# Attention, product-key experts, mLSTM, cross-attention, MLP and pooled-window mixing layers

A Trainium2 kernel in Tile, and a series of changes to it. Each change is traced through the code, then its result is given.

The kernel keeps 512 rows as four `X[t]` tiles of 128 by 1024 and runs a chain of layers over them. `wload` brings weights in through `raw` and splits them into `wh` and `wl`, and `mm3` issues three matmuls per product on the tensor engine into PSUM. Layers that contract over features read a transposed copy (`H2`, `XT`) that `to_T` builds with tensor-engine transposes and split copies. `later` puts such a transpose on the list `pend`, and `flush` issues it at a chosen point, for instance in `tm_stage` before the odd `evac`, and in `fm_first` between the pass over columns 0 to 255 and the pass over 256 to 511. Tile derives the semaphores and slot waits from the order of the code, so the place of a `flush` decides what a reader sees.

## The inputs

The reference program's inputs, by name, type and shape:

~~~text
x: float32 [1, 512, 1024]
c: float32 [1, 1024]
ctx: float32 [1, 256, 1024]
c_ctx: float32 [1024]
w_mod: float32 [1, 1024, 6144]
b_mod: float32 [1, 6144]
norm1_g: float32 [1, 1024]
norm2_g: float32 [1, 1024]
w_in: float32 [1, 1024, 4352]
attn_sink: float32 [1, 8]
conv_w: float32 [1, 3, 512]
w_attn_out: float32 [1, 512, 1024]
w_conv_out: float32 [1, 512, 1024]
w_mix_out: float32 [1, 1024, 1024]
peer_w_q: float32 [1, 1024, 2048]
peer_sub_keys: float32 [1, 8, 2, 128, 128]
peer_u: float32 [1, 16384, 1024]
peer_v: float32 [1, 16384, 1024]
final_g: float32 [1024]
mem_2: float32 [1, 256, 1024]
mlstm_w_in_2: float32 [1, 1024, 3080]
mlstm_gate_b_2: float32 [1, 8]
mlstm_conv_w_2: float32 [1, 4, 1024]
mlstm_norm_g_2: float32 [1, 1024]
mlstm_w_out_2: float32 [1, 1024, 1024]
pool_w_2: float32 [1, 4, 256, 256]
pool_scale_2: float32 [1, 1024]
mem_w_kv_2: float32 [1024, 2048]
xattn_wq_2: float32 [2, 1024, 1024]
xattn_wo_2: float32 [2, 1024, 1024]
mlp_w1_2: float32 [2, 1024, 4096]
mlp_b1_2: float32 [2, 4096]
mlp_w2_2: float32 [2, 4096, 1024]
mlp_b2_2: float32 [2, 1024]
ln_g_2: float32 [2, 3, 1024]
ln_b_2: float32 [2, 3, 1024]
~~~

## The kernel

This version passes the check below. Parts that the changes do not touch are left out, as marked.

~~~python
import math
from contextlib import ExitStack
import numpy as np
import concourse.bass as bass
import concourse.tile as tile
from concourse import mybir
from concourse.masks import make_identity
F32 = mybir.dt.float32
F32R = mybir.dt.float32r
BF16 = mybir.dt.bfloat16
F16 = mybir.dt.float16
I32 = mybir.dt.int32
U32 = mybir.dt.uint32
AF = mybir.ActivationFunctionType
ALU = mybir.AluOpType
AX = mybir.AxisListType
PSUM = bass.MemoryType.PSUM
P = 128
T = 512
NT = 4
D = 1024
KT = 8
NEG = -1.0e30
EPS = 1e-6
LN_EPS = 1e-5
ALPHA = 4.0 ** 0.25
class Net:
    def __init__(self, tc, ins, out, dbg=None):
        self.tc, self.nc, self.i, self.out = tc, tc.nc, ins, out
        self.dbg = dbg or {}
        self.pend = []
    def pool(self, name, side="left", bufs=1):
        return self.tc.tile_pool(name=name, bufs=bufs, side=side, reuse_waits="tile")
    def psum(self, name, bufs):
        return self.tc.tile_pool(name=name, bufs=bufs, space=PSUM, reuse_waits="tile")
    def open_ps(self, order="tac"):
        self.ps_es = ExitStack()
        for x in order:
            setattr(self, "ps" + x, self.ps_es.enter_context(self.psum("ps" + x, 4 if x == "a" else 2)))
    def other(self, n):
        return self.psc if n else self.pst
    def split(self, h, l, src):
        self.nc.scalar.copy(h, src)
        self.nc.vector.tensor_sub(l, src, h.bitcast(F32))
    def wload(self, src, pool=None):
        n, wp = src.shape[-1], pool or self.wp
        raw = self.rawp.tile([P, 2048], F32, tag="raw", name="raw")
        self.nc.sync.dma_start(raw[:, :n], src)
        parts = []
        for j in range(0, n, 1024):
            wh = wp.tile([P, 1024], F32R, tag="wh", name="wh")
            wl = wp.tile([P, 1024], F32R, tag="wl", name="wl")
            m = min(1024, n - j)
            self.split(wh[:, :m], wl[:, :m], raw[:, j : j + m])
            parts.append((wh, wl))
        return parts
    def mm3(self, ps, a, b, start, stop):
        mm = self.nc.tensor.matmul
        mm(ps, a[0], b[0], start=start, stop=False)
        mm(ps, a[0], b[1], start=False, stop=False)
        mm(ps, a[1], b[0], start=False, stop=stop)
    def fm(self, ps, halves, ft, X, cols=slice(0, T), nk=8, width=256):
        kk = 1024 // width
        for k in range(nk):
            wh, wl = halves[k // kk]
            s = slice((k % kk) * width + ft * P, (k % kk) * width + (ft + 1) * P)
            self.mm3(ps, (wh[:, s], wl[:, s]), (X[0][:, k, cols], X[1][:, k, cols]), k == 0, k == nk - 1)
# ... lines 68 to 77 left out
    def to_T(self, x, X, t, npart=P):
        nc = self.nc
        for b in range(2):
            ps = self.pst.tile([P, 512], F32, tag="t", name="psT")
            for j in range(4):
                k = 4 * b + j
                nc.tensor.transpose(ps[:, j * P : (j + 1) * P], x[:, k * P : (k + 1) * P], self.ident)
            v = ps.rearrange("p (k t) -> p k t", k=4)
            s = slice(t * P, (t + 1) * P)
            self.split(X[0][:, 4 * b : 4 * b + 4, s], X[1][:, 4 * b : 4 * b + 4, s], v)
    def later(self, *a):
        self.pend.append(a)
    def flush(self):
        for a in self.pend:
            self.to_T(*a)
        self.pend = []
    def rsqrt(self, v, scale, eps, name):
        nc, n = self.nc, v.shape[-1]
        a, b, y, w = (self.sm.tile([P, n], F32, tag=f"rs{z}_{n}", name=f"{name}{z}", bufs=6 if z == 2 else 3) for z in range(4))
# ... lines 97 to 110 left out
    def rms(self, x, tmp):
        ss = self.sm.tile([P, 1], F32, tag="rms_ss", name="rms_ss")
        self.nc.scalar.activation(tmp, x, AF.Square, scale=1.0 / 32.0, accum_out=ss)
        return self.rsqrt(ss, 1.0, EPS, "rms")
    def dump(self, name, ap, dst=None):
        if name in self.dbg:
            d = self.dbg[name] if dst is None else dst(self.dbg[name])
            self.nc.sync.dma_start(d, ap)
    def dump_T(self, name, X, nk=KT, n=T):
        if name in self.dbg:
            with self.pool("dbgp", side="right") as dp:
                for k in range(nk):
                    s = dp.tile([P, n], F32, tag="d", name="d")
                    self.nc.vector.tensor_add(s, X[0][:, k, :].bitcast(F32), X[1][:, k, :].bitcast(F32))
                    self.nc.sync.dma_start(self.dbg[name][k * P : (k + 1) * P, :], s)
    def tm_stage(self, X, wsrc, evac, side, nwp=2):
        with self.pool("wx", side=side, bufs=8 - 2 * nwp) as wx:
            w = [self.wload(wsrc[c], wx if c >= nwp else None) for c in range(4)]
            for t in range(NT):
                for half in range(2):
                    ps = self.psa.tile([P, 512], F32, tag="a", name=f"tm{t}")
                    for c in range(2):
                        self.tm(ps[:, c * 256 : (c + 1) * 256], w[2 * half + c], X, t)
                    if half == 1:
                        self.flush()
                    evac(t, half, ps)
    def build(self, upto="z"):
        with ExitStack() as es:
# ... lines 139 to 143 left out
            self.dramp = es.enter_context(tc.tile_pool(name="dram", bufs=1, space=bass.MemoryType.DRAM))
            self.ident = self.cp.tile([P, P], F32, name="ident")
            make_identity(nc, self.ident)
            self.kvd = self.dramp.tile([4, P, 1024], F32, name="kvd")
# ... lines 148 to 160 left out
            self.ps_es.close()
    def gemv(self, raw, j, row, dst, junk):
        self.nc.vector.scalar_tensor_tensor(
            junk, raw[:, j * D : (j + 1) * D], 1.0, row, op0=ALU.mult, op1=ALU.mult, accum_out=dst
        )
    def row(self, dst, cols):
        for b in range(2):
            ps = self.psc.tile([P, 512], F32, tag="c", name="psrow")
# ... lines 169 to 174 left out
    def front(self):
        tc, nc, i, cp = self.tc, self.nc, self.i, self.cp
        left = ExitStack()
        modb = cp.tile([P, 32], F32, name="modb")
        mod = self.mod = cp.tile([P, 32], F32, name="mod")
        n2c = self.n2c = cp.tile([P, 8], F32, name="n2c")
        acol = cp.tile([P, 8], F32, name="acol")
        n1c = cp.tile([P, 8], F32, name="n1c")
        b1c = cp.tile([P, 8], F32, name="b1c")
        scc = cp.tile([P, 2, 8], F32, name="scc")
        crow = cp.tile([P, D], F32, tag="crow", name="crow")
        rope = cp.tile([P, 2, NT, 32], F32, name="rope")
        sink = cp.tile([P, 8], F32, name="sink")
        convw = cp.tile([P, 12], F32, name="convw")
        nsink = cp.tile([P, 8], F32, name="nsink")
        identb = cp.tile([P, P], BF16, name="identb")
        masks = cp.tile([P, 2, P], BF16, name="masks")
# ... lines 192 to 203 left out
        H = [actp.tile([P, KT, T], F32R, name=f"h{j}") for j in range(2)]
        HC = None
        attn_es = ExitStack()
        self.attn_in = attn_es.enter_context(self.pool("attn_in", side="right"))
        V = [self.attn_in.tile([P, 6, P], F32R, name=f"v{j}") for j in range(2)]
        KC = [self.attn_in.tile([P, 2, 256], F32R, name="kch"), self.attn_in.tile([P, 256], F32R, name="kcl")]
        K = [self.attn_in.tile([P, 2, T], F32R, name="kh"), self.attn_in.tile([P, T], F32R, name="kl")]
        Q = self.attn_in.tile([P, 2, 4, T], F32R, name="q")
        HALF = (slice(0, 64), slice(64, P))
# ... lines 213 to 218 left out
        with self.pool("start", side="right") as sp, self.pool("start2", side="right", bufs=2) as sp2, \
                ExitStack() as s3_es:
            cc = sp.tile([P, KT, 2], F32, name="cc")
            brow = sp.tile([2, D], F32, tag="rowb", name="brow")
            mrow = sp.tile([2, D], F32, name="mrow")
            ccrow = sp.tile([P, D], F32, tag="rowa", name="ccrow")
            sel2 = sp.tile([2, 2, P], F32, name="sel2")
            junk = sp.tile([P, D], BF16, name="junk")
            MT = [sp.tile([P, KT, 256], F32R, tag=f"mt{j}", name=f"mt{j}") for j in range(2)]
# ... lines 228 to 241 left out
            for m in range(2):
                xt = sp2.tile([P, D], F32, tag="xt", name="memt", bufs=4)
# ... lines 244 to 248 left out
            gv = [self.psa.tile([P, 512], F32, tag="a", name=f"gv{b}") for b in range(2)]
            def mem_kv(c, pool, tag):
                w = self.wload(i["mem_w_kv"][c])
                ps = pool.tile([P, 512], F32, tag=tag, name="pskv")
# ... lines 253 to 258 left out
                kv = sp2.tile([P, 512], F32, tag="kv", name="kv")
# ... lines 260 to 262 left out
            for c in range(4):
                raw = wmp.tile([P, 2048], F32, tag="wm", name="wm")
# ... lines 265 to 269 left out
                raw = wmp.tile([P, 2048], F32, tag="wm", name="wm")
# ... lines 271 to 275 left out
            for t in range(NT):
                xt = sp2.tile([P, D], F32, tag="xt", name="xt", bufs=4)
# ... lines 278 to 287 left out
            HC = [sp.tile([P, KT, 256], F32R, tag=f"mt{j}", name=f"hc{j}") for j in range(2)]
            rows = {}
            def mkrows(z):
                rows[z] = a, b = [sp.tile([P, D], F32, tag="row" + nm, name="row" + nm) for nm in "ab"]
                self.row(a, scc[:, z])
                for h in range(2):
                    hs = slice(h * 512, (h + 1) * 512)
                    ps = self.psc.tile([P, 512], F32, tag="c", name="psrow1")
# ... lines 296 to 298 left out
            for t in range(6):
                if t == 4:
                    mkrows(1)
                if t >= 4:
                    xt = sp2.tile([P, D], F32, tag="xt", name="xt", bufs=4)
# ... lines 304 to 307 left out
                y = sp3.tile([P, D], F32, tag="xn", name="xn", bufs=1)
# ... lines 309 to 319 left out
            def do_rope(src, n, t, dst):
# ... lines 321 to 328 left out
                t1 = sp3.tile([P, 512], F32, tag="rt1", name="rt1")
                t2 = sp3.tile([P, 512], F32, tag="rt2", name="rt2")
# ... lines 331 to 337 left out
            for t in range(NT):
                ps = self.psa.tile([P, 512], F32, tag="a", name="pskv2")
                self.tm(ps[:, :256], w2, H, t)
                self.split(V[0][:, t], V[1][:, t], ps[:, P:256])
                kr = sp3.tile([P, 512], F32, tag="qr", name="kr")
                do_rope(ps[:, :P], 2, t, kr[:, :P])
                pt = self.psc.tile([P, 512], F32, tag="c", name="pskT")
# ... lines 345 to 347 left out
            pt = self.psc.tile([P, 512], F32, tag="c", name="pskcT")
            for m in range(2):
                ps = self.psa.tile([P, 512], F32, tag="a", name="pskc")
                self.tm(ps[:, :256], w2, HC, m)
                self.split(V[0][:, 4 + m], V[1][:, 4 + m], ps[:, P:256])
                kr = sp3.tile([P, 512], F32, tag="qr", name="kcr")
# ... lines 354 to 357 left out
            for t in range(NT):
                ps = self.psa.tile([P, 512], F32, tag="a", name="psq")
                for c in range(2):
                    self.tm(ps[:, c * 256 : (c + 1) * 256], w[c], H, t)
                qr = sp3.tile([P, 512], F32, tag="qr", name="qr")
                do_rope(ps, 8, t, qr)
                pt = self.psc.tile([P, 512], F32, tag="c", name="psqT")
# ... lines 365 to 375 left out
        Z = [actp2.tile([P, 4, T], F32R, name=f"z{j}") for j in range(2)]
        A = [actp2.tile([P, 4, T], F32R, name=f"at{j}") for j in range(2)]
        with self.pool("att", side="right", bufs=2) as ap, self.psum("ps_s", 2) as ps_s, \
                self.psum("ps_o", 1) as ps_o, self.psum("ps_m", 1) as ps_m:
            def conv_tile(w, c, j):
# ... lines 381 to 383 left out
                for n in range(3):
                    ps[n] = ps_m.tile([P, 512], F32, tag="m", name=f"cv{n}")
                    self.fm(ps[n], w[n], j, H)
                    if n == 0:
                        sb[0] = ap.tile([P, T], F32, tag="cg", name="cg", bufs=1)
                        nc.scalar.copy(sb[0], ps[0])
                    if n == 1:
                        m = ap.tile([P, T + 2], F32, tag="cm", name="cm")
# ... lines 392 to 394 left out
                        a = ap.tile([P, T], F32, tag="ca", name="ca")
# ... lines 396 to 411 left out
            def scores(n, kv):
                loc = [b for b in (n - 1, n, n + 1) if 0 <= b < NT]
                nk = 256 + P * len(loc)
                qs = slice(n * P, (n + 1) * P)
                ptiles = []
                for g in range(4):
                    ps = ps_s.tile([P, 1024], F32, tag="s", name="ps_s")
                    lo = 512 - P * len(loc)
                    ks = slice(loc[0] * P, (loc[-1] + 1) * P)
                    own = HALF[kv]
                    mm = nc.tensor.matmul
                    mm(ps[:, lo:512], Q[:, kv, g, qs], K[0][:, kv, ks], start=True, stop=False)
                    mm(ps[:, 512:768], Q[:, kv, g, qs], KC[0][:, kv], start=True, stop=False)
                    if n:
                        mm(ps[:, lo : lo + P], identb, masks[:, 0], start=False, stop=False)
                    if n < NT - 1:
                        mm(ps[:, 512 - P : 512], identb, masks[:, 1], start=False, stop=False)
                    mm(ps[:, lo:512], Q[own, kv, g, qs], K[1][own, ks], start=False, stop=True)
                    mm(ps[:, 512:768], Q[own, kv, g, qs], KC[1][own], start=False, stop=True)
                    ps = ps[:, lo : 768]
                    hd = kv * 4 + g
                    sm = lambda nm: self.sm.tile([P, 1], F32, tag=nm, name=nm)
                    mx, nm, es_, zs, rz = sm("mx"), sm("nm"), sm("es"), sm("zs"), sm("rz")
                    nc.vector.reduce_max(mx, ps, axis=AX.X)
                    nc.vector.tensor_scalar(nm, mx, -0.125, nsink[:, hd : hd + 1], op0=ALU.mult, op1=ALU.min)
                    p = ap.tile([P, 640], F32, tag=f"p{g}", name="p")
                    nc.scalar.activation(p[:, :nk], ps, AF.Exp, bias=nm, scale=0.125, accum_out=zs)
                    nc.scalar.activation(es_, sink[:, hd : hd + 1], AF.Exp, bias=nm)
                    nc.vector.tensor_add(zs, zs, es_)
                    nc.vector.reciprocal(rz, zs)
                    nc.vector.tensor_scalar_mul(p[:, :nk], p[:, :nk], rz)
                    ptiles.append(p)
                return ptiles
            def values(n, kv, ptiles):
# ... lines 446 to 448 left out
                po = ps_o.tile([P, 512], F32, tag="o", name="po")
                blocks = loc + [4, 5]
                for x, b in enumerate(blocks):
                    pt = ps_m.tile([P, 512], F32, tag="pt", name="pt", bufs=2)
# ... lines 453 to 456 left out
                    PT = [ap.tile([P, 512], F32R, tag=f"pt{j}", name=f"pt{j}") for j in range(2)]
# ... lines 458 to 463 left out
            for x, u in enumerate(units):
                pts, nxt = nxt, scores(*units[x + 1]) if x + 1 < len(units) else None
                if x in (0, 2, 4):
                    next(filler, None)
                values(*u, pts)
            next(filler, None)
# ... lines 470 to 473 left out
        M = [right.enter_context(self.pool("merged", side="right")).tile([P, KT, T], F32R, name="mg0")]
        M.append(right.enter_context(self.pool("merged2", side="right")).tile([P, KT, T], F32R, name="mg1"))
        self.open_ps("atc")
        with self.pool("mtmp", side="right", bufs=2) as mp:
            for c in range(4):
                wga, wgv = self.wload(i["w_in"][9 + c]), self.wload(i["w_in"][13 + c])
                wac = self.wload(i["w_ac"][c])
                for j in range(2):
                    f = 2 * c + j
                    t = []
                    for w, act, half in ((wga, A, 0), (wgv, Z, 1)):
                        pg = self.psa.tile([P, 512], F32, tag="a", name="pg")
                        self.fm(pg, w, j, H)
                        sg = mp.tile([P, T], F32, tag=f"sg{half}", name="sg")
                        nc.scalar.activation(sg, pg, AF.Sigmoid)
                        py = self.other(half).tile([P, 512], F32, tag="tc"[half], name="py")
# ... lines 490 to 494 left out
                for pc in range(8 + 4 * c, 12 + 4 * c):
                    raw = self.rawp.tile([P, 2048], F32, tag="raw", name="raw")
                    nc.sync.dma_start(raw, i["w_mod2"][pc - 8])
                    for j in range(2):
                        f = 2 * pc + j
                        junk = mp.tile([P, D], BF16, tag="junk", name="junk", bufs=1)
# ... lines 501 to 505 left out
        X1 = self.X = [res.tile([P, D], F32, name=f"x_{t}") for t in range(NT)]
        self.hh_es = ExitStack()
        xp = self.hh_es.enter_context(self.pool("h2b"))
        H2 = self.H2 = [xp.tile([P, KT, T], F32R, name=f"h2{j}") for j in range(2)]
        self.mix_es = ExitStack()
        mp = self.mix_es.enter_context(self.pool("mix2", bufs=2))
        with self.pool("mix", side="right") as rp:
            a2, g1 = rp.tile([P, D], F32, name="a2row"), rp.tile([P, D], F32, name="g1row")
            b2 = rp.tile([P, D], F32, name="b2row")
# ... lines 515 to 519 left out
            G2 = self.G2 = cp.tile([P, D], F32, tag="crow", name="g2row")
# ... lines 521 to 523 left out
            def evac(t, half, ps):
                cs = slice(half * 512, half * 512 + 512)
                tmp = mp.tile([P, D], F32, tag="y", name="mixy")
                nc.vector.tensor_mul(tmp[:, :512], ps, g1[:, cs])
                nc.vector.tensor_add(X1[t][:, cs], X1[t][:, cs], tmp[:, :512])
                if half == 1:
                    y = mp.tile([P, D], F32, tag="y", name="xn")
                    r = self.rms(X1[t], y)
                    nc.vector.scalar_tensor_tensor(y, X1[t], r, a2, op0=ALU.mult, op1=ALU.mult)
                    nc.vector.tensor_add(y, y, b2)
                    self.later(y, H2, t)
            self.tm_stage(M, i["w_mix"], evac, "right", nwp=3)
        right.close()
        if "x1" in self.dbg:
            for t in range(NT):
                self.nc.sync.dma_start(self.dbg["x1"][t * P : (t + 1) * P], X1[t])
        self.dump_T("h2", H2)
    def peer(self):
        tc, nc, i = self.tc, self.nc, self.i
        actd = self.dramp.tile([64, P, 1024], F32, name="actd")
        gd = self.dramp.tile([32, P, 2048], F32, name="gd")
# ... lines 545 to 550 left out
        VAL = rp.tile([P, NT, 16, 16], F32, name="val")
        IDX = rp.tile([P, NT, 16, 16], U32, name="idx")
        GT = rp.tile([P, 4, T], F16, name="gt")
        iota_n = rp.tile([P, P, 8], F16, name="iota_n")
        iota16 = rp.tile([P, 16], F32, name="iota16")
# ... lines 556 to 560 left out
        def top(hp):
            for t in range(NT):
                ts_ = slice(t * P, (t + 1) * P)
                sc2 = scp.tile([P, P], F32, tag="sc2", name="sc2")
                self.top16(VAL[:, t, hp], IDX[:, t, hp], scs[hp][:, ts_], sc2)
        with self.pool("qk", side="right", bufs=2) as qp, self.pool("keys", side="right") as kp:
            keys = []
            for b in range(2):
                raw = self.rawp.tile([P, 2048], F32, tag="raw", name="raw")
# ... lines 570 to 572 left out
                kh = kp.tile([P, 1024], F32R, name=f"kh{b}")
                kl = kp.tile([P, 1024], F32R, name=f"kl{b}")
                self.split(kh, kl, kraw[:, b * 1024 : (b + 1) * 1024])
                keys.append((kh, kl))
            first = self.fm_first([self.wload(i["w_pq"][c]) for c in range(2)], H2)
            self.mix_es.close()
            def score(hp, q):
                pss = self.psc.tile([P, 512], F32, tag="c", name="pss")
                kh, kl = keys[hp // 8]
                ks = slice((hp % 8) * P, (hp % 8 + 1) * P)
                self.mm3(pss, (kh[:, ks], kl[:, ks]), q, True, True)
                sf = qp.tile([P, T], F32, tag="sf", name="sf")
                nc.scalar.copy(sf, pss)
                pss = self.pst.tile([P, 512], F32, tag="t", name="psst")
                for t in range(NT):
                    ts_ = slice(t * P, (t + 1) * P)
                    nc.tensor.transpose(pss[:, ts_], sf[:, ts_], self.ident)
                sc = scp.tile([P, T], F32, tag="sc", name="sc", bufs=LAG + 2)
                nc.scalar.copy(sc, pss)
                scs.append(sc)
                if hp >= LAG:
                    top(hp - LAG)
            last = None
            for hp in range(16):
# ... lines 597 to 601 left out
                else:
                    pq = self.psa.tile([P, 512], F32, tag="a", name="pq")
                    self.fm(pq, w, j, H2)
                q = [qp.tile([P, T], F32R, tag=f"q{z}", name=f"pq{z}") for z in range(2)]
# ... lines 606 to 614 left out
        for c in range(64):
            w = self.wload(i["peer_u"][c])
            a = uact.tile([P, 1024], F32, tag="act", name="act")
            for j in range(2):
                ps = self.psa.tile([P, 512], F32, tag="a", name="psu")
# ... lines 620 to 631 left out
        right.close()
        self.hh_es.close()
        self.ps_es.close()
        self.va_es = ua
        self.xt_es = ExitStack()
        with self.psum("ps_v", 1) as ps_v, self.pool("v1", side="right", bufs=2) as v2:
            po = [[ps_v.tile([P, 512], F32, name=f"po{t}{h}") for h in range(2)] for t in range(NT)]
            def part(t, ga, w, first, last):
                ts_ = slice(t * P, (t + 1) * P)
                mm = nc.tensor.matmul
                for x, (st, mvs) in enumerate(((0, (0, 1)), (1, (0,)))):
                    for mv in mvs:
                        for h in range(2):
                            mm(po[t][h], ga[st][:, ts_], w[mv][:, h * 512 : (h + 1) * 512],
                               start=first and x == 0 and mv == 0, stop=last and x == 1)
            late = []
            for b in range(16):
                g = v2.tile([P, 32, P], F32, tag="g", name="g")
                nc.sync.dma_start(g, gd[:, :, b * P : (b + 1) * P].rearrange("c p f -> p c f"))
                for c in range(4 * b, 4 * b + 4):
                    a = v2.tile([P, 1024], F32, tag="a", name="va", bufs=4)
                    nc.sync.dma_start(a, actd[c])
                    w = self.wload(i["peer_v"][:, c * 2048 : (c + 1) * 2048])
                    for j in range(2):
                        m = v2.tile([P, T], F32, tag="m", name="m")
# ... lines 657 to 662 left out
                        ga = [v2.tile([P, T], F32R, tag=f"ga{z}", name=f"ga{z}", bufs=6) for z in range(2)]
                        self.split(ga[0], ga[1], m)
                        if c < 61:
                            for t in range(NT):
                                part(t, ga, w[j], c == 0 and j == 0, False)
                        else:
                            late.append((ga, w[j]))
            fg = v2.tile([P, D], F32, tag="a", name="fg", bufs=4)
            nc.sync.dma_start(fg, i["final_g"].partition_broadcast(P))
            for t in range(NT):
                for x, (ga, w) in enumerate(late):
                    part(t, ga, w, False, x == len(late) - 1)
                for h in range(2):
                    cs = slice(h * 512, h * 512 + 512)
                    y = v2.tile([P, T], F32, tag="m", name="vy")
                    nc.vector.tensor_mul(y, po[t][h], self.G2[:, cs])
                    nc.vector.tensor_add(X[t][:, cs], X[t][:, cs], y)
                self.dump("x2", X[t], lambda d: d[t * P : (t + 1) * P])
                junk = v2.tile([P, D], F32, tag="a", name="junk", bufs=4)
                r = self.rms(X[t], junk)
                nc.vector.scalar_tensor_tensor(X[t], X[t], r, fg, op0=ALU.mult, op1=ALU.mult)
                self.dump("b1", X[t], lambda d: d[t * P : (t + 1) * P])
        lnp = self.lnp = self.res_es.enter_context(self.pool("lnrows"))
        self.xsums = [None] * NT
        self.lng = lnp.tile([P, D], F32, name="lng")
        self.lnb = lnp.tile([P, D], F32, name="lnb")
        ua.close()
        xtp = self.xt_es.enter_context(self.pool("xt"))
        XT = self.XT = [xtp.tile([P, KT, T], F32R, name=f"xt{j}") for j in range(2)]
        self.open_ps()
        for t in range(NT):
            self.later(X[t], XT, t)
            if t == 1:
                self.flush()
    def top16(self, v, x, s, s2):
        dv = self.nc.vector
        dv.max(v[:, 0:8], s)
        dv.max_index(x[:, 0:8], v[:, 0:8], s)
        dv.match_replace(s2, v[:, 0:8], s, -3.0e38)
        dv.max(v[:, 8:16], s2)
        dv.max_index(x[:, 8:16], v[:, 8:16], s2)
    def routing(self, VAL, IDX, GT, iota_n, iota16, u1, u2, gd):
        nc = self.nc
        for t in range(NT):
            BEST = u1.tile([P, 8, 16], F32, tag="best", name="best")
            POS = u1.tile([P, 8, 16], U32, tag="pos", name="pos")
            fi = u1.tile([P, 16, 16], F32, tag="fi", name="fi")
            nc.vector.tensor_copy(fi, IDX[:, t])
            for hh in range(4):
                cand = u1.tile([P, 2, 16, 16], F32, tag="cand", name="cand")
                cand2 = u1.tile([P, 256], F32, tag="cand2", name="cand2")
# ... lines 714 to 722 left out
            G = u1.tile([P, 8, 16], F32, tag="g16", name="g16")
            nc.vector.tensor_sub(G, BEST, BEST[:, :, 0:1].to_broadcast([P, 8, 16]))
            nc.scalar.activation(G, G, AF.Exp)
            zs = u1.tile([P, 8], F32, tag="zs", name="gzs")
# ... lines 727 to 730 left out
            J = []
            for z in range(2):
                pz = u1.tile([P, P], U32, tag="pz", name="pz")
# ... lines 734 to 737 left out
                pf = u1.tile([P, P], F32, tag="pf", name="pf")
                nc.vector.tensor_copy(pf, pz)
                jz = u1.tile([P, P], F32, tag=f"j{z}", name="jz")
                for hf in range(2):
                    eq = u1.tile([P, 64, 16], F32, tag="eq", name="eq")
# ... lines 743 to 753 left out
            pt = self.pst.tile([P, 512], F32, tag="t", name="pjt")
# ... lines 755 to 758 left out
            r = u1.tile([P, P], F32, tag="r", name="r")
# ... lines 760 to 763 left out
            for c in range(8):
                gs = u2.tile([P, P, 16], F32, tag="gs", name="gs")
                for b in range(2):
                    t0 = t * P + c * 16 + b * 8
                    bc = lambda z: GT[:, z, None, t0 : t0 + 8].to_broadcast([P, P, 8])
                    oh = [u2.tile([P, P, 8], F16, tag=f"oh{z}", name="oh") for z in range(4)]
# ... lines 770 to 773 left out
                    for q in range(2):
                        pg = self.psc.tile([P, 512], F32, tag="c", name="pg")
# ... lines 776 to 788 left out
    def new_xt(self, side):
        es = ExitStack()
        xp = es.enter_context(self.pool("xt", side=side))
        return es, [xp.tile([P, KT, T], F32R, name=f"xt{j}") for j in range(2)]
    def ln_rows(self, l, n):
        self.nc.sync.dma_start(self.lng, self.i["ln_g"][3 * l + n].partition_broadcast(P))
        self.nc.sync.dma_start(self.lnb, self.i["ln_b"][3 * l + n].partition_broadcast(P))
    def residual(self, t, half, y, alpha=ALPHA):
        x = self.X[t][:, half * 512 : half * 512 + 512]
        if half == 0:
            self.xsum = self.sm.tile([P, 2], F32, tag="xsum", name="xsum", bufs=6)
            self.xsums[t] = self.xsum
        self.nc.vector.scalar_tensor_tensor(
            x, x, alpha, y, op0=ALU.mult, op1=ALU.add, accum_out=self.xsums[t][:, half : half + 1]
        )
    def ln(self, t, XT, name=None):
        nc, x, xs = self.nc, self.X[t], self.xsums[t]
        nm = self.sm.tile([P, 1], F32, tag="lnm", name="lnm")
        nc.vector.tensor_scalar(nm, xs[:, 0:1], xs[:, 1:2], -1.0 / D, op0=ALU.add, op1=ALU.mult)
        junk = self.lnp.tile([P, D], BF16, tag="lnj", name="lnj")
        ss = self.sm.tile([P, 1], F32, tag="lnss", name="lnss")
        nc.scalar.activation(junk, x, AF.Square, bias=nm, accum_out=ss)
        y = self.cp.tile([P, D], F32, tag="crow", name="lny")
        nc.vector.scalar_tensor_tensor(y, x, nm, self.lng, op0=ALU.add, op1=ALU.mult)
        r = self.rsqrt(ss, 1.0 / D, LN_EPS, "ln")
        nc.vector.scalar_tensor_tensor(x, y, r, self.lnb, op0=ALU.mult, op1=ALU.add)
        if name:
            self.dump(name, x, lambda d: d[t * P : (t + 1) * P])
        if XT is not None:
            self.later(x, XT, t)
    def fm_first(self, ws, X):
        pss = []
        for cols in (slice(0, 256), slice(256, 512)):
            n = 0
            for w in ws:
                for j in range(2):
                    if cols.start == 0:
                        pss.append(self.psa.tile([P, 512], F32, tag="a", name="psf"))
                    self.fm(pss[n][:, cols], w, j, X, cols=cols)
                    n += 1
            self.flush()
        return pss
    def mlstm(self):
        tc, nc, i, XT = self.tc, self.nc, self.i, self.XT
        vd = self.dramp.tile([4, P, 1024], F32, name="vd")
        right = ExitStack()
        vp = right.enter_context(self.pool("mv", side="right"))
        sel = vp.tile([4, 4, P], F32R, name="sel")
        ones = vp.tile([P, 2], F32R, name="ones")
        PC = vp.tile([P, 14 * 4], F32, name="pc")
        NA = [vp.tile([4, T], F32R, name=f"na{z}") for z in range(2)]
        cmask = vp.tile([P, NT, P], BF16, name="cmask")
        identb = vp.tile([P, P], BF16, name="identb2")
        qkp = right.enter_context(self.pool("mqk", side="right"))
        QK = [qkp.tile([P, KT, T], F32R, name=f"mqk{j}") for j in range(2)]
# ... lines 844 to 847 left out
        sel0 = self.lnp.tile([4, 4, P], F32, tag="lnj", name="sel0")
# ... lines 849 to 852 left out
        onef = self.sm.tile([P, 2], F32, tag="onef", name="onef")
        nc.gpsimd.memset(onef, 1.0)
        nc.scalar.copy(ones, onef)
        cw, ngc, gb = (vp.tile([P, n], F32, name=nm) for n, nm in ((32, "mcw"), (8, "mng"), (1, "mgb")))
# ... lines 857 to 859 left out
        with self.pool("min", side="left", bufs=2) as mp, ExitStack() as rows_es:
            rw = rows_es.enter_context(self.pool("mrow", side="right"))
            def conv(ps, f):
                m = mp.tile([P, T + 3], F32, tag="m", name="m", bufs=4)
                a = mp.tile([P, T], F32, tag="a", name="a")
                nc.vector.memset(m[:, 0:3], 0.0)
                nc.scalar.copy(m[:, 3:], ps)
                w = cw[:, 4 * f : 4 * f + 4]
                nc.vector.tensor_scalar_mul(a, m[:, 3:], w[:, 3:4])
                for z in range(3):
                    nc.vector.scalar_tensor_tensor(a, m[:, z : z + T], w[:, z : z + 1], a, op0=ALU.mult, op1=ALU.add)
                nc.scalar.activation(a, a, AF.Silu)
                self.split(QK[0][:, f], QK[1][:, f], a)
            pss = self.fm_first([self.wload(i["ml_in"][c]) for c in range(2)], XT)
            for f in range(4):
                conv(pss[f], f)
            wg = self.wload(i["ml_gate"])
            pg = self.psc.tile([P, 512], F32, tag="c", name="pgate")
            for k in range(KT):
                s = slice(k * 64, (k + 1) * 64)
                self.mm3(pg[:64], (wg[0][0][:, s], wg[0][1][:, s]), (XT[0][:, k], XT[1][:, k]), k == 0, k == 7)
            row = lambda nm, n=T: rw.tile([4, n], F32, name=nm)
# ... lines 882 to 894 left out
            R = rw.tile([4, 14, P], F32, name="R")
            init = row("init", 8)
            nc.vector.memset(init, 0.0)
            A = row("A")
# ... lines 899 to 913 left out
            for c in range(2, 4):
                w = self.wload(i["ml_in"][c])
                for j in range(2):
                    ps = self.psa.tile([P, 512], F32, tag="a", name="psqk")
                    self.fm(ps, w, j, XT)
                    conv(ps, 2 * c + j)
            for c in range(4):
                w = self.wload(i["ml_in"][4 + c])
                for t2 in range(2):
                    ps = self.psa.tile([P, 512], F32, tag="a", name="psv")
                    for t in range(2):
                        self.tm(ps[:, t * 256 : (t + 1) * 256], w, XT, 2 * t2 + t)
                    v = mp.tile([P, T], F32, tag="v", name="v")
                    nc.scalar.copy(v, ps)
                    nc.sync.dma_start(vd[c][:, t2 * T : (t2 + 1) * T], v)
                if c == 0:
                    pc = self.psc.tile([P, 512], F32, tag="c", name="pcols")
# ... lines 931 to 936 left out
        HN = [hn.tile([P, D], F32, name=f"hn{t}") for t in range(NT)]
        with self.pool("mcore", side="left", bufs=2) as mp:
            og = []
            for h in range(4):
                V = self.wload(vd[h])[0]
                pe = [self.pst.tile([P, 512], F32, tag="t", name=f"pe{z}") for z in range(2)]
# ... lines 943 to 946 left out
                W = []
                for J in range(NT):
                    n = T - J * P
                    ps = self.psa.tile([P, 512], F32, tag="a", name="psS")
# ... lines 951 to 953 left out
                    e = mp.tile([P, T], F32, tag="e", name="e")
# ... lines 955 to 961 left out
                    w = [mp.tile([P, n], F32R, tag=f"w{J}{z}", name=f"w{J}{z}", bufs=1) for z in range(2)]
                    self.split(w[0], w[1], e[:, :n])
                    W.append(w)
                dens, ss = (self.sm.tile([P, 4], F32, tag=nm, name=nm) for nm in ("den", "hss"))
                for I in range(NT):
                    ps = self.psa.tile([P, 512], F32, tag="a", name="psn")
# ... lines 968 to 985 left out
                    junk = mp.tile([P, 256], F32, tag="hj", name="hj", bufs=1)
# ... lines 987 to 991 left out
                w = self.wload(i["ml_in"][8 + h])
                og.append(self.wp.tile([P, 1024], F32R, tag="wh" if h % 2 else "wl", name="og"))
                for j in range(2):
                    f = 2 * h + j
                    ps = self.psc.tile([P, 512], F32, tag="c", name="pso")
                    self.fm(ps, w, j, XT)
                    a = og[h][:, j * T : (j + 1) * T].bitcast(F32)
                    nc.scalar.activation(a, ps, AF.Sigmoid)
                    nc.vector.tensor_scalar_mul(a, a, ngc[:, f : f + 1])
        right.close()
        yp = ExitStack()
        ypp = yp.enter_context(self.pool("my", side="right"))
        Y = [ypp.tile([P, KT, T], F32R, name=f"my{j}") for j in range(2)]
        with self.pool("myt", side="right", bufs=2) as mp:
            for t in range(NT):
                ts_ = slice(t * P, (t + 1) * P)
                for b in range(2):
                    ps = self.psc.tile([P, 512], F32, tag="c", name="psyT")
# ... lines 1010 to 1012 left out
                    y = mp.tile([P, 4, P], F32, tag="y", name="y")
# ... lines 1014 to 1024 left out
        def evac(t, half, ps):
            self.residual(t, half, ps)
            if half:
                self.ln(t, XT, "L0a")
# ... lines 1029 to 1031 left out
    def xattn(self, l):
# ... lines 1033 to 1035 left out
        O = [oe.enter_context(self.pool(f"xo{j}", side=other)).tile([P, KT, T], F32R, name=f"xo{j}") for j in range(2)]
        with self.pool("xa", side=other, bufs=2) as xp, self.pool("xa4", side=other, bufs=4) as xp4:
            pq = self.fm_first([self.wload(i["xq"][4 * l + c]) for c in range(2)], XT)
            for h in range(4):
                if h >= 2:
                    w = self.wload(i["xq"][4 * l + h])
                    pq += [self.psa.tile([P, 512], F32, tag="a", name="pxq") for _ in range(2)]
                    for j in range(2):
                        self.fm(pq[2 * h + j], w, j, XT)
                Q = [xp.tile([P, 2, T], F32R, tag=f"q{z}", name=f"xq{z}") for z in range(2)]
# ... lines 1046 to 1048 left out
                for tp in range(2):
                    ps = self.pst.tile([P, 512], F32, tag="t", name="pxs")
# ... lines 1051 to 1056 left out
                    sm = lambda nm: self.sm.tile([P, 2], F32, tag=nm, name=nm)
# ... lines 1058 to 1060 left out
                    p = xp4.tile([P, 2, 256], F32, tag="p", name="xp", bufs=3)
# ... lines 1062 to 1065 left out
                    pt = self.psc.tile([P, 512], F32, tag="c", name="pxt")
# ... lines 1067 to 1071 left out
                    PT = [xp4.tile([P, 512], F32R, tag=f"pt{z}", name=f"xpt{z}", bufs=2) for z in range(2)]
                    self.split(PT[0], PT[1], pt)
                    po = self.psc.tile([P, 512], F32, tag="c", name="pxo")
# ... lines 1075 to 1085 left out
        def evac(t, half, ps):
            self.residual(t, half, ps)
            if half:
                self.ln(t, XT2, f"L{l}b")
# ... lines 1090 to 1092 left out
    def mlp(self, l):
# ... lines 1094 to 1096 left out
        XN = None
        xe = None
        nxt = l == 1 and None
        X = self.X
        with self.pool("mlpc", side=other) as cp, self.pool("mlp", side=other, bufs=2) as mp:
            b1 = cp.tile([P, 32], F32, name="b1")
            b2 = cp.tile([P, D], F32, name="b2")
            nc.sync.dma_start(b1, i["b1"][l])
            nc.sync.dma_start(b2, i["b2"][l].partition_broadcast(P))
            self.ln_rows(l, 2)
            def layer1(g):
                ws = [self.wload(i["w1"][16 * l + 2 * g + c]) for c in range(2)]
                if g == 0:
                    pss = self.fm_first(ws, XT)
                Hg = [mp.tile([P, 4, T], F32R, tag=f"hg{z}", name=f"hg{z}") for z in range(2)]
                for f in range(4):
                    if g == 0:
                        ps = pss[f]
                    else:
                        ps = self.psa.tile([P, 512], F32, tag="a", name="ps1")
                        self.fm(ps, ws[f // 2], f % 2, XT)
                    r = mp.tile([P, T], F32, tag="r", name="r")
                    r2 = mp.tile([P, T], F32, tag="r2", name="r2")
                    nc.scalar.activation(r, ps, AF.Relu, bias=b1[:, 4 * g + f : 4 * g + f + 1])
                    nc.scalar.activation(r2, r, AF.Square)
                    self.split(Hg[0][:, f], Hg[1][:, f], r2)
                return Hg
            def layer2(g, Hg):
                ws = []
                for z in range(2):
                    ws += self.wload(i["w2"][8 * l + g][:, 2048 * z : 2048 * z + 2048])
                for t in range(NT):
                    for half in range(2):
                        ps = self.other(half).tile([P, 512], F32, tag="tc"[half], name="ps2")
                        for c in range(2):
                            self.tm(ps[:, c * 256 : (c + 1) * 256], [ws[2 * half + c]], Hg, t, nk=4)
                        cs = slice(half * 512, half * 512 + 512)
                        if g == 7:
                            self.residual(t, half, ps, 1.0)
                        else:
                            nc.vector.tensor_add(X[t][:, cs], X[t][:, cs], ps)
                    if g == 7:
                        self.ln(t, None, f"L{l}c")
            Hg = layer1(0)
            for t in range(NT):
                nc.vector.scalar_tensor_tensor(X[t], X[t], ALPHA, b2, op0=ALU.mult, op1=ALU.add)
            for g in range(8):
                nx = layer1(g + 1) if g < 7 else None
                layer2(g, Hg)
                Hg = nx
        self.xt_es.close()
    def poolmix(self):
        nc, i = self.nc, self.i
        X = self.X
        self.side = "left"
        with self.pool("pm", side="right") as pp, self.pool("pm2", side="right", bufs=2) as p2:
            band = pp.tile([P, 4 * 272], F32R, name="band")
            bf = p2.tile([P, 4 * 272], F32, tag="bf", name="bf")
            nc.sync.dma_start(bf, i["pm_band"])
            nc.scalar.copy(band, bf)
            rc = pp.tile([P, 4, P], F32, name="rc")
            nc.sync.dma_start(rc, i["pm_rc"])
            scale = pp.tile([P, D], F32, name="pms")
            nc.sync.dma_start(scale, i["pool_scale"].partition_broadcast(P))
            raw = self.rawp.tile([P, 2048], F32, tag="raw", name="raw")
            nc.sync.dma_start(raw, i["pool_w"])
            w = []
            for z in range(2):
# ... lines 1165 to 1169 left out
                wh = self.wp.tile([P, 1024], F32R, tag="wh", name="wh")
                wl = self.wp.tile([P, 1024], F32R, tag="wl", name="wl")
                self.split(wh, wl, r)
                w.append((wh, wl))
            self.xt_es, XT = self.new_xt("left")
            self.ln_rows(1, 0)
            xss = []
            def window(t):
                xs = [p2.tile([P, D], F32R, tag=f"xs{z}", name=f"xs{z}") for z in range(2)]
                xss.append(xs)
                self.split(xs[0], xs[1], X[t])
                Df = [p2.tile([P, KT, P], F32R, tag=f"df{z}", name=f"df{z}") for z in range(2)]
                for b in range(2):
                    ps = self.psc.tile([P, 512], F32, tag="c", name="psd")
                    for j in range(4):
                        k = 4 * b + j
                        g = 272 * (k // 2)
                        m = band[:, g : g + P] if t == 0 else band[:, g + P : g + 2 * P]
                        o = ps[:, j * P : (j + 1) * P]
                        ks = slice(k * P, (k + 1) * P)
                        nc.tensor.matmul(o, xs[0][:, ks], m, start=True, stop=False)
                        nc.tensor.matmul(o, xs[1][:, ks], m, start=False, stop=t == 0)
                        if t:
                            for z in range(2):
                                nc.tensor.matmul(o[:, :16], xss[t - 1][z][:, ks], band[:, g + 2 * P : g + 272],
                                                 start=False, stop=z == 1)
                    src = ps.rearrange("p (k t) -> p k t", k=4)
                    if t == 0:
                        d = p2.tile([P, 2, 2, P], F32, tag="d", name="d")
                        nc.vector.tensor_mul(d, ps.rearrange("p (g k t) -> p g k t", g=2, k=2),
                                             rc[:, 2 * b : 2 * b + 2, None].to_broadcast([P, 2, 2, P]))
                        src = d.rearrange("p g k t -> p (g k) t")
                    self.split(Df[0][:, 4 * b : 4 * b + 4], Df[1][:, 4 * b : 4 * b + 4], src)
                return Df
            nxt = window(0)
            for t in range(NT):
                Df, nxt = nxt, window(t + 1) if t < 3 else None
                pss = []
                for half in range(2):
                    ps = self.psa.tile([P, 512], F32, tag="a", name="psy")
                    for g2 in range(2):
                        g = 2 * half + g2
                        for kk in range(2):
                            s = slice((g2 * 2 + kk) * 256, (g2 * 2 + kk + 1) * 256)
                            self.mm3(ps[:, g2 * 256 : (g2 + 1) * 256], (Df[0][:, 2 * g + kk], Df[1][:, 2 * g + kk]),
                                     (w[half][0][:, s], w[half][1][:, s]), kk == 0, kk == 1)
                    pss.append(ps)
                self.flush()
                for half in range(2):
                    self.residual(t, half, pss[half])
                self.ln(t, XT, "L1a")
        self.XT = XT
def prep(a):
# ... lines 1223 to 1228 left out
    def cols(v):
        return np.ascontiguousarray(v.reshape(-1, P).T)
# ... lines 1231 to 1261 left out
    H = 4
# ... lines 1263 to 1305 left out
def kernel(**inputs):
# ... lines 1307 to 1310 left out
    for name, a in prep(inputs).items():
        arrays[f"in_{name}"] = a
        ins[name] = nc.dram_tensor(f"in_{name}", a.shape, mybir.dt.from_np(a.dtype), kind="ExternalInput").ap()
    out = nc.dram_tensor("out", (T, D), F32, kind="ExternalOutput").ap()
# ... lines 1315 to 1319 left out
~~~

## The check

Each version is built for the chip and then run in the instruction-level simulator with its race detector on. The run must end, and the outputs must be finite and agree with the reference within bounds. A version can fail by a data race (a PSUM bank conflict among them), a semaphore race, a deadlock, NaN or inf, wrong values, a read of memory that it has not written, or a refusal by the build. The simulator fills memory that was never written with NaN and refuses most reads of bytes that still belong to an earlier tile. Tile gives a tile its slot at its first write; tiles of one tag take their slots in the order in which the code first writes them, while other ready work may be reordered; a deadlock over slots is found when the kernel is built.

## Change 1, to the kernel above

~~~diff
--- before.py
+++ after.py
@@ -1104,6 +1104,8 @@
             nc.sync.dma_start(b1, i["b1"][l])
             nc.sync.dma_start(b2, i["b2"][l].partition_broadcast(P))
             self.ln_rows(l, 2)
+            for t in range(NT):
+                nc.vector.scalar_tensor_tensor(X[t], X[t], ALPHA, b2, op0=ALU.mult, op1=ALU.add)
             def layer1(g):
                 ws = [self.wload(i["w1"][16 * l + 2 * g + c]) for c in range(2)]
                 if g == 0:
@@ -1138,8 +1140,6 @@
                     if g == 7:
                         self.ln(t, None, f"L{l}c")
             Hg = layer1(0)
-            for t in range(NT):
-                nc.vector.scalar_tensor_tensor(X[t], X[t], ALPHA, b2, op0=ALU.mult, op1=ALU.add)
             for g in range(8):
                 nx = layer1(g + 1) if g < 7 else None
                 layer2(g, Hg)
@@ -1173,10 +1173,9 @@
                 w.append((wh, wl))
             self.xt_es, XT = self.new_xt("left")
             self.ln_rows(1, 0)
-            xss = []
-            def window(t):
+            prev = None
+            for t in range(NT):
                 xs = [p2.tile([P, D], F32R, tag=f"xs{z}", name=f"xs{z}") for z in range(2)]
-                xss.append(xs)
                 self.split(xs[0], xs[1], X[t])
                 Df = [p2.tile([P, KT, P], F32R, tag=f"df{z}", name=f"df{z}") for z in range(2)]
                 for b in range(2):
@@ -1191,7 +1190,7 @@
                         nc.tensor.matmul(o, xs[1][:, ks], m, start=False, stop=t == 0)
                         if t:
                             for z in range(2):
-                                nc.tensor.matmul(o[:, :16], xss[t - 1][z][:, ks], band[:, g + 2 * P : g + 272],
+                                nc.tensor.matmul(o[:, :16], prev[z][:, ks], band[:, g + 2 * P : g + 272],
                                                  start=False, stop=z == 1)
                     src = ps.rearrange("p (k t) -> p k t", k=4)
                     if t == 0:
@@ -1200,11 +1199,7 @@
                                              rc[:, 2 * b : 2 * b + 2, None].to_broadcast([P, 2, 2, P]))
                         src = d.rearrange("p g k t -> p (g k) t")
                     self.split(Df[0][:, 4 * b : 4 * b + 4], Df[1][:, 4 * b : 4 * b + 4], src)
-                return Df
-            nxt = window(0)
-            for t in range(NT):
-                Df, nxt = nxt, window(t + 1) if t < 3 else None
-                pss = []
+                prev = xs
                 for half in range(2):
                     ps = self.psa.tile([P, 512], F32, tag="a", name="psy")
                     for g2 in range(2):
@@ -1213,10 +1208,7 @@
                             s = slice((g2 * 2 + kk) * 256, (g2 * 2 + kk + 1) * 256)
                             self.mm3(ps[:, g2 * 256 : (g2 + 1) * 256], (Df[0][:, 2 * g + kk], Df[1][:, 2 * g + kk]),
                                      (w[half][0][:, s], w[half][1][:, s]), kk == 0, kk == 1)
-                    pss.append(ps)
-                self.flush()
-                for half in range(2):
-                    self.residual(t, half, pss[half])
+                    self.residual(t, half, ps)
                 self.ln(t, XT, "L1a")
         self.XT = XT
 def prep(a):
~~~

The change moves the `ALPHA` scaling and `b2` addition ahead of `layer1(0)` in `mlp`, and folds `window` into one loop in `poolmix` without its `flush` call. Two things are to be checked: whether every pending `to_T` reads `X[t]` as `ln` left it, before the scaling, and whether the columns of `XT` that `poolmix` queues are written before the first pass of `fm_first` reads them.

`tm_stage` calls `self.flush()` before `evac(t, half, ps)` when `half` is 1, and `evac` in `xattn` then queues `X[t]` through `ln`. After four trips the entry for t = 3 is still pending. `mlp` now overwrites `X[3]` with ALPHA times itself plus `b2` before `fm_first` flushes, so the pending `to_T` puts scaled values into columns 384 to 511. This is a fault, but it yields finite numbers that only a comparison of outputs can show.

In `poolmix`, `self.new_xt("left")` makes fresh `xt0` and `xt1`, which only `to_T` writes. Each trip ends in `self.ln(t, XT, "L1a")`, which appends an entry, and no line of the loop empties `pend`, so four entries remain.

The next `fm_first`, in `xattn`, runs its `slice(0, 256)` pass before `self.flush()`. Its first `mm(ps, a[0], b[0], start=start, stop=False)` reads `xt0` columns of t = 0 and 1. Nothing has written them, and their bytes still count as an earlier tile's. The simulator refuses this read, so the run stops before any output is compared.

Verdict: it reads memory that it has not written, or goes out of bounds.

Result: the version read memory that it had not written, or went out of bounds.

~~~text
RuntimeError: Attempt to read data for sbuf tensor xt0_24354 (id: 3162) accessed memory that's potentially conflicting with
  - xt0_20526 (line 792, 
~~~

## Change 2, to the kernel above

~~~diff
--- before.py
+++ after.py
@@ -463,17 +463,16 @@
             nxt = scores(*units[0])
             for x, u in enumerate(units):
                 pts, nxt = nxt, scores(*units[x + 1]) if x + 1 < len(units) else None
-                if x in (0, 2, 4):
+                if u[1] == 0:
                     next(filler, None)
                 values(*u, pts)
-            next(filler, None)
         self.dump_T("attn", A, nk=4)
         self.dump_T("cv", Z, nk=4)
         attn_es.close()
         right = ExitStack()
         M = [right.enter_context(self.pool("merged", side="right")).tile([P, KT, T], F32R, name="mg0")]
         M.append(right.enter_context(self.pool("merged2", side="right")).tile([P, KT, T], F32R, name="mg1"))
-        self.open_ps("atc")
+        self.open_ps()
         with self.pool("mtmp", side="right", bufs=2) as mp:
             for c in range(4):
                 wga, wgv = self.wload(i["w_in"][9 + c]), self.wload(i["w_in"][13 + c])
~~~

The change advances `filler` on units whose second element is 0, drops the call after the loop, and opens the later PSUM pools in default order. Two things are to be checked: whether `filler` is advanced often enough that all of `Z` is written before it is read, and whether `pst`, `psa` and `psc` are first written only after `ps_s`, `ps_o` and `ps_m` release their banks.

The old code advanced `filler` at `x` 0, 2 and 4 and once after the loop, four times. A unit is unpacked as `(n, kv)` by `scores(n, kv)`. `n` runs over the four row blocks and `kv` over the two entries of `HALF`, and `A` needs each of the eight pairs once. Four of them have `kv` 0, so `if u[1] == 0:` also advances the generator four times. Every advance lies inside the `att` block, ahead of the merge loop that reads `Z`, and Tile orders those reads after the writes. The kernel above passes with four advances, so all of `Z` is written.

`ps_s` takes two slots of `[P, 1024]` F32, four banks. `ps_o` takes one, and `ps_m` takes one for `m` and two for `pt`, eight in all. The `with` that holds them ends before `self.open_ps()`. The default order places two `pst` banks, then four `psa`, then two `psc`, also eight. A first write there waits for the tile that held the bank. Those tiles are read by attention and convolution code of the `att` block that needs nothing from the merge loop, so each wait ends.

Verdict: it passes the check.

Result: the version passed the check.

## Change 3, to the kernel above

~~~diff
--- before.py
+++ after.py
@@ -507,9 +507,7 @@
         self.hh_es = ExitStack()
         xp = self.hh_es.enter_context(self.pool("h2b"))
         H2 = self.H2 = [xp.tile([P, KT, T], F32R, name=f"h2{j}") for j in range(2)]
-        self.mix_es = ExitStack()
-        mp = self.mix_es.enter_context(self.pool("mix2", bufs=2))
-        with self.pool("mix", side="right") as rp:
+        with self.pool("mix", side="right") as rp, self.pool("mix2", side="right", bufs=2) as mp:
             a2, g1 = rp.tile([P, D], F32, name="a2row"), rp.tile([P, D], F32, name="g1row")
             b2 = rp.tile([P, D], F32, name="b2row")
             nc.vector.tensor_add(mod, mod, modb)
@@ -531,7 +529,7 @@
                     r = self.rms(X1[t], y)
                     nc.vector.scalar_tensor_tensor(y, X1[t], r, a2, op0=ALU.mult, op1=ALU.mult)
                     nc.vector.tensor_add(y, y, b2)
-                    self.later(y, H2, t)
+                    self.to_T(y, H2, t)
             self.tm_stage(M, i["w_mix"], evac, "right", nwp=3)
         right.close()
         if "x1" in self.dbg:
@@ -575,7 +573,6 @@
                 self.split(kh, kl, kraw[:, b * 1024 : (b + 1) * 1024])
                 keys.append((kh, kl))
             first = self.fm_first([self.wload(i["w_pq"][c]) for c in range(2)], H2)
-            self.mix_es.close()
             def score(hp, q):
                 pss = self.psc.tile([P, 512], F32, tag="c", name="pss")
                 kh, kl = keys[hp // 8]
@@ -662,7 +659,7 @@
                         )
                         ga = [v2.tile([P, T], F32R, tag=f"ga{z}", name=f"ga{z}", bufs=6) for z in range(2)]
                         self.split(ga[0], ga[1], m)
-                        if c < 61:
+                        if c < 62:
                             for t in range(NT):
                                 part(t, ga, w[j], c == 0 and j == 0, False)
                         else:
~~~

The change puts `mix2` on the right side within the `mix` block, transposes `y` into `H2` at once, and moves the `late` threshold from 61 to 62. Two things are to be checked: whether `mix2` fits beside `mix`, `wx` and the `merged` pools with each `y` transposed before its slot is reused, and whether each `po` still accumulates every chunk once with its stop last.

Tag `y` of `mix2` has two slots of 4 KiB. On either side the pool is open while `tm_stage` has `mix`, `wx`, `merged` and `merged2` open, so the bytes in use there do not grow, and it closes before `right.close()`. `self.to_T(y, H2, t)` follows the addition of `b2`. Its eight transposes need two `psT` tiles, each freed by its own `split`, and nothing in them waits for the next `mixy`. That tile's slot is therefore released in turn. All four blocks of `H2` are written before `fm_first` reads them, with `pend` empty.

Chunks 0 to 61 call `part` at once, 124 pairs, and chunks 62 and 63 leave four pairs in `late`, within the six `ga` slots. Together these are 128, 64 chunks of two. `start` is true only for `c == 0 and j == 0` with the first operands, and `stop` only in the last `late` pair. Each `po` fills one 2 KiB bank. By the Trainium skill's PSUM page a first matmul clears written-bits within its own bank only, so no sum disturbs another.

Verdict: it passes the check.

Result: the version passed the check.

## Change 4, on top of change 3

~~~diff
--- before.py
+++ after.py
@@ -659,7 +659,7 @@
                         )
                         ga = [v2.tile([P, T], F32R, tag=f"ga{z}", name=f"ga{z}", bufs=6) for z in range(2)]
                         self.split(ga[0], ga[1], m)
-                        if c < 62:
+                        if c < 61:
                             for t in range(NT):
                                 part(t, ga, w[j], c == 0 and j == 0, False)
                         else:
~~~

The change lowers the threshold for immediate `part` calls from 62 to 61, so the products of one more chunk are kept in `late` until after the loop. Two things are to be checked: whether the six slots of each `ga` tag hold every pair in `late` until its last `part` reads it, and whether `wp` has enough `wh` and `wl` slots for the weights that `late` keeps.

`late` now receives chunks 61, 62 and 63 with two values of `j` each, six pairs. Tags `ga0` and `ga1` have `bufs=6`. Pairs of chunks 0 to 60 go through `part` at once, 24 matmuls each, and their slots return. The pair of chunk 63 with `j` 1 takes the sixth slot, and no later line writes a `ga` tile, so nothing waits for a slot that `late` holds. The closing loop reads all six pairs for every `t`, and the pair with `x` 5 carries `stop`.

One `wload` of 2048 columns writes two `wh` and two `wl`, so three chunks hold six of each. `self.tm_stage(M, i["w_mix"], evac, "right", nwp=3)` keeps three such loads in `wp` live through its four trips, with the fourth in `wx` at `8 - 2 * nwp` = 2 slots. `wp` therefore has at least six slots per tag. Chunk 60's weights are free once its immediate matmuls end, so chunk 63 gets its two. No `wload` stands between chunk 63 and the last `part`.

Verdict: it passes the check.

Result: the version passed the check.
